# Last two groups of TensorE trace matmuls moved behind the two-turn loop, with a `MOSTLY = 12` wait added at the end of the `close` body

A Trainium2 kernel in Tile, reviewed for correctness before it was run.

## The reference

~~~python
import numpy as np
def setup_inputs():
    B, N = 8, 2176
    return {
        "a": np.random.randn(B, N, N).astype(np.float32),
        "b": np.random.randn(B, N, N).astype(np.float32),
    }
def reference(a, b):
    prod = np.matmul(a, b)
    traces = np.diagonal(prod, axis1=1, axis2=2).sum(axis=-1)
    return traces.astype(np.float32)
import numpy as _np_drawn
_drawn = setup_inputs
def setup_inputs():
    _np_drawn.random.seed(228853995)
    return _drawn()
~~~

## The kernel before

This version passed the check below.

~~~python
from contextlib import ExitStack
import concourse.bass as bass
import concourse.tile as tile
from concourse import mybir
from concourse.ordered_engine_set import OrderedEngineSet
from concourse._compat import with_exitstack
class Counted:
    def __init__(self, nc, name):
        self.sem, self.count = nc.alloc_semaphore(name), 0
    def by(self, ins, n=1):
        ins.then_inc(self.sem, n)
        self.count += n
        return self.count
@with_exitstack
def tile_matmul_trace_kernel(
    ctx: ExitStack,
    tc: tile.TileContext,
    a: bass.AP,
    b: bass.AP,
    out: bass.AP,
):
    nc = tc.nc
    P = 128
    BATCH, N, N2 = a.shape
    assert N == N2 and N % P == 0
    NT = N // P
    SIX, FIVE = 6, 5
    TWICE = 2 * SIX
    assert TWICE + FIVE == NT
    LAST = BATCH - 1
    FIRST = 2
    bf16 = mybir.dt.bfloat16
    f32 = mybir.dt.float32
    MUL, ADD = mybir.AluOpType.mult, mybir.AluOpType.add
    SLOTS = 3
    ON_TENSOR, TAKEN, CLOSE = 4, 5, 6
    SHARE = N - ON_TENSOR * P
    def sbuf(name, shape, dtype):
        return nc.alloc_sbuf_tensor(name, shape, dtype).ap()
    def psum(name, shape):
        return nc.alloc_psum_tensor(name, shape, f32).ap()
    at = sbuf("at", [P, NT, N], bf16)
    a_six = sbuf("a_six", [P, TWICE, N], bf16)
    rows_b = sbuf("rows_b", [P, NT, N], bf16)
    five, b_six = rows_b[:, 0:FIVE, :], rows_b[:, FIVE:, :]
    identity32 = sbuf("identity32", [P, P], f32)
    identity16 = sbuf("identity16", [P, P], bf16)
    ones = sbuf("ones", [P, 1], f32)
    sums = sbuf("sums", [P, TAKEN * BATCH], f32)
    late = sbuf("late", [P, 8], f32)
    diagonal = sbuf("diagonal", [P, P], bf16)
    result = sbuf("result", [P, BATCH], f32)
    slots = [psum(f"aT{k}", [P, 8, P]) for k in range(SLOTS)]
    trace_ps = psum("trace", [P, 4 * P])[:, 0:P]
    total = psum("total", [P, 4 * P])[0:1, 0:TAKEN * BATCH]
    groups = [(0, SIX, FIVE), (SIX * P, SIX, FIVE + SIX), (TWICE * P, FIVE, 0)]
    def tiles_of(rows, start, m):
        words = rows.bitcast(f32)
        dst = at[:, :, start:start + P * m].rearrange("q v (p r) -> q v p r", r=m)
        pairs, singles = [], []
        for first, bm, v in groups:
            if bm % 2 == 0:
                for t in range(bm // 2):
                    pairs.append((v + 2 * t, first // 2 + t, bm // 2))
            else:
                singles += [(v + r, first + r, bm) for r in range(bm)]
        for v, c0, step in pairs:
            yield (
                [(f32, r, words[:, r, c0:c0 + step * (P - 1) + 1:step]) for r in range(m)],
                dst[:, v:v + 2, :, :],
                lambda ps: ps[:, 0:m, :].bitcast(bf16).rearrange("q r (p s) -> q s p r", s=2),
            )
        each = 16 // m
        for at0 in range(0, len(singles), each):
            some = singles[at0:at0 + each]
            yield (
                [
                    (bf16, n * m + r, rows[:, r, c0:c0 + step * (P - 1) + 1:step])
                    for n, (_, c0, step) in enumerate(some) for r in range(m)
                ],
                dst[:, some[0][0]:some[0][0] + len(some), :, :],
                lambda ps, k=len(some): ps.bitcast(bf16).rearrange("q a b -> q (a b)")[
                    :, 0:k * m * P
                ].rearrange("q (n r p) -> q n p r", r=m, p=P),
            )
    six_tiles = [
        t for g in range(2)
        for t in tiles_of(a_six[:, g * SIX:(g + 1) * SIX, :], g * SIX * P, SIX)
    ]
    five_tiles = list(tiles_of(five, TWICE * P, FIVE))
    tiles = five_tiles + six_tiles
    EACH, HEAD = len(tiles), len(five_tiles)
    NECK = HEAD + len(six_tiles) // 2
    on_vector = [n for n in range(EACH) if n % 4 == 3]
    on_scalar = [n for n in range(EACH) if n not in on_vector]
    assert HEAD - 1 in on_vector and on_scalar[-1] == EACH - 1
    UPTO_HEAD = 1 + on_vector.index(HEAD - 1)
    def flat(t):
        return t.rearrange("p r k -> p (r k)")
    def six(src):
        return src[0:TWICE * P, :].rearrange("(g p r) k -> p g (r k)", g=2, r=SIX)
    def rows_of(src, start, m, r0, r1):
        return src[start:start + P * m, :].rearrange("(p r) k -> p (r k)", r=m)[:, r0 * N:r1 * N]
    by_twos = "p (g r) k -> p g (r k)"
    class Piece:
        def __init__(self, v0, v1, lo=0, hi=N):
            self.v0, self.v1, self.lo, self.hi = v0, v1, lo, hi
            start, m, base = next(g for g in groups if g[2] <= v0 < g[2] + g[1])
            r0, r1 = v0 - base, v1 - base
            assert r1 <= m and (v1 - v0 == 1 or (lo, hi) == (0, N))
            self.dst = flat(rows_b[:, v0:v1, :])[:, lo:hi + (v1 - v0 - 1) * N]
            src = b[LAST, start:start + P * m, :].rearrange("(p r) k -> p (r k)", r=m)
            self.src = src[:, r0 * N + lo:(r1 - 1) * N + hi]
    END = NT - 1
    pieces = [
        Piece(0, 5), Piece(5, 9), Piece(9, 11), Piece(11, 13), Piece(13, 14), Piece(14, 15),
        Piece(15, 16), Piece(END, NT, 6 * P, N), Piece(END, NT, 2 * P, 6 * P), Piece(END, NT, 0, 2 * P),
    ]
    whole = [piece for piece in pieces if piece.v1 < NT]
    long, middle, short = pieces[len(whole):]
    def counted(name):
        return Counted(nc, name)
    def semaphore(name):
        return nc.alloc_semaphore(name)
    d_a6, d_a5, d_b6, d_b5 = (counted(f"load_{x}") for x in ("a6", "a5", "b6", "b5"))
    d_a12, d_row = counted("load_a12"), counted("load_row")
    d_late = [counted(f"late{n}") for n in range(len(pieces))]
    zeros, ready, rounded = counted("zeros"), counted("ready"), counted("rounded")
    moved, clear = semaphore("moved"), semaphore("clear")
    for_scalar, for_vector = semaphore("for_scalar"), semaphore("for_vector")
    free = [semaphore(f"free{k}") for k in range(SLOTS)]
    uses = [len(range(k, EACH, SLOTS)) for k in range(SLOTS)]
    landed = semaphore("landed")
    scalar_done, vector_done = counted("scalar_done"), counted("vector_done")
    product, added = counted("product"), counted("added")
    parts, summed, resulted = counted("parts"), counted("summed"), counted("resulted")
    stored = counted("stored")
    gp, act, sp, dve, pe = nc.gpsimd, nc.scalar, nc.sync, nc.vector, nc.tensor
    words = flat(b_six[:, 0:2 * FIRST, :].bitcast(f32))
    def fetch(count, dst, src):
        count.by(gp.dma_start(out=dst, in_=src), 16)
    for r, issuer in enumerate((act, sp)):
        load = issuer.dma_start(
            out=words[:, r * N:(r + 1) * N], in_=rows_of(a[0], TWICE * P, FIVE, r, r + 1),
        )
        tc.no_tile_sem_insts.add(load.ins.name)
        d_row.by(load, 16)
    tc.close()
    tc.compile()
    fetch(d_a5, flat(five[:, FIRST:, :]), rows_of(a[0], TWICE * P, FIVE, FIRST, FIVE))
    fetch(d_a6, a_six.rearrange(by_twos, g=2), six(a[0]))
    for k in range(SLOTS):
        sp.sem_inc(free[k], 1 + uses[k])
    sp.sem_inc(clear)
    for n in range(BATCH):
        sp.wait_ge(d_a5.sem, 16 * (n + 1))
        if n == 0:
            sp.wait_ge(rounded.sem, 1)
        sp.sem_inc(moved)
        sp.wait_ge(d_a6.sem, 16 * (n + 1))
        sp.sem_inc(moved)
        if n == LAST:
            sp.wait_ge(d_a12.sem, 16)
        sp.sem_inc(moved)
    for k, piece in enumerate(whole):
        sp.wait_ge(d_late[k].sem, 16)
        sp.sem_inc(landed, piece.v1 - piece.v0)
    for n in range(BATCH):
        if n == 0:
            gp.wait_ge(zeros.sem, 2)
            for t in (identity32, identity16):
                ready.by(gp.affine_select(
                    out=t, in_=t, compare_op=mybir.AluOpType.not_equal, fill=1.0, base=0,
                    pattern=[[-1, P]], channel_multiplier=1,
                ))
        else:
            gp.wait_ge(product.sem, 2 * n - 1)
            fetch(d_a5, flat(five), rows_of(a[n], TWICE * P, FIVE, 0, FIVE))
            gp.wait_ge(scalar_done.sem, n)
            if n < LAST:
                fetch(d_a6, a_six.rearrange(by_twos, g=2), six(a[n]))
            else:
                for g, load in enumerate((d_a6, d_a12)):
                    fetch(
                        load, flat(a_six[:, g * SIX:(g + 1) * SIX, :]),
                        rows_of(a[n], g * SIX * P, SIX, 0, SIX),
                    )
        gp.wait_ge(for_vector, len(on_vector) * n + UPTO_HEAD)
        if n < LAST:
            fetch(d_b5, flat(five), rows_of(b[n], TWICE * P, FIVE, 0, FIVE))
            if n:
                gp.wait_ge(product.sem, 2 * n)
            fetch(d_b6, b_six.rearrange(by_twos, g=2), six(b[n]))
            continue
        for k, piece in enumerate(pieces):
            if k == 1:
                gp.wait_ge(product.sem, 2 * n)
            fetch(d_late[k], piece.dst, piece.src)
    act.wait_ge(d_row.sem, 16 * FIRST)
    rounded.by(act.copy(out=flat(five[:, 0:FIRST, :]), in_=words))
    with nc.Fori(0, BATCH, engines=OrderedEngineSet([act.engine])):
        act.wait_ge(clear, 1).then_inc(clear, -1)
        for k, t in enumerate(on_scalar):
            _, dst, view = tiles[t]
            act.wait_ge(for_scalar, 1 + k)
            ins = act.copy(out=dst, in_=view(slots[t % SLOTS]))
            ins.then_inc(free[t % SLOTS] if t != on_scalar[-1] else scalar_done.sem, 1)
        act.wait_ge(for_scalar, len(on_scalar)).then_inc(for_scalar, -len(on_scalar))
    ready.by(dve.memset(ones, 1.0))
    for t in (identity32, identity16):
        zeros.by(dve.memset(t, 0.0))
    zeros.by(dve.memset(diagonal, 0.0))
    dve.memset(sums, 0.0)
    def multiply_reduce(x, y, acc, out=None):
        return dve.tensor_tensor_reduce(
            out=x if out is None else out, in0=x, in1=y, scale=1.0, scalar=0.0,
            op0=MUL, op1=ADD, accum_out=acc,
        )
    once = nc.alloc_register(dve.engine, "once")
    dve.reg_mov(once, 1)
    with nc.Fori(
        0, dve.snap(once, min_val=1, max_val=BATCH), engines=OrderedEngineSet([dve.engine]),
        hint_back_edge=True,
    ):
        for n in range(BATCH):
            for k, t in enumerate(on_vector):
                _, dst, view = tiles[t]
                if k == 0 and n:
                    dve.wait_ge(product.sem, 2 * n).then_inc(clear, 1)
                dve.wait_ge(for_vector, len(on_vector) * n + k + 1)
                ins = dve.tensor_copy(out=dst, in_=view(slots[t % SLOTS]))
                if t != on_vector[-1]:
                    ins.then_inc(free[t % SLOTS], 1)
                else:
                    vector_done.by(ins)
            dve.wait_ge(vector_done.sem, n + 1).then_inc(free[on_vector[-1] % SLOTS], 1)
            dve.wait_ge(scalar_done.sem, n + 1).then_inc(free[on_scalar[-1] % SLOTS], 1)
            if n == LAST:
                continue
            for k, (load, t, v0) in enumerate(((d_b5, five, 0), (d_b6, b_six, FIVE))):
                dve.wait_ge(load.sem, 16 * (n + 1))
                product.by(multiply_reduce(
                    flat(at[:, v0:v0 + t.shape[1], :]), flat(t), sums[:, TAKEN * n + k:TAKEN * n + k + 1],
                ))
        taken = TAKEN * LAST
        for k, piece in enumerate(pieces):
            if piece is middle:
                continue
            if piece is whole[-1]:
                dve.wait_ge(parts.sem, k)
                parts.by(dve.reduce_sum(
                    out=sums[:, taken:taken + 1], in_=late[:, 0:k], axis=mybir.AxisListType.X,
                ))
            place = {whole[-1]: 1, long: 2, short: 3}.get(piece)
            acc = late[:, k:k + 1] if place is None else sums[:, taken + place:taken + place + 1]
            end = piece.hi if piece is short else N - CLOSE * P if piece is long else SHARE
            dve.wait_ge(d_late[k].sem, 16)
            x, y = (t[:, piece.v0:piece.v1, piece.lo:end] for t in (at, rows_b))
            parts.by(multiply_reduce(x, y, acc))
        dve.wait_ge(added.sem, 1)
        parts.by(multiply_reduce(identity32, trace_ps, sums[:, taken + 4:], out=diagonal))
        dve.wait_ge(summed.sem, 1)
        resulted.by(dve.reduce_sum(
            out=result[:1, :], in_=total.rearrange("o (b n) -> o b n", n=TAKEN),
            axis=mybir.AxisListType.X,
        ))
    alone = OrderedEngineSet([pe.engine])
    with nc.Fori(0, 2, engines=alone) as turn:
        fork = nc.cur_bb
        pe.br_eq(turn, 1, on_true="close", on_false="stream")
        with nc.body("close", valid_engines=alone):
            last = on_scalar[-1] % SLOTS
            pe.wait_ge(free[last], 1 + uses[last])
            pe.matmul(trace_ps, diagonal, diagonal, start=True, stop=False)
            x, y = flat(at), flat(rows_b)
            with nc.Fori(SHARE, SHARE + END * N, N, engines=alone) as first:
                pe.wait_ge(landed, 1).then_inc(landed, -1)
                for c in range(ON_TENSOR):
                    block = bass.ds(first + c * P, P)
                    pe.matmul(trace_ps, x[:, block], y[:, block], start=False, stop=False)
            for k, piece in enumerate(pieces):
                if piece in (long, middle):
                    pe.wait_ge(d_late[k].sem, 16)
                    for c in range(N - CLOSE * P if piece is long else piece.lo, piece.hi, P):
                        block = slice(END * N + c, END * N + c + P)
                        ins = pe.matmul(
                            trace_ps, x[:, block], y[:, block],
                            start=False, stop=piece is middle and c + P == piece.hi,
                        )
            added.by(ins)
            pe.br("meet")
        with nc.body("stream", valid_engines=alone):
            pe.wait_ge(ready.sem, 3)
            with nc.Fori(0, BATCH, engines=alone, hint_back_edge=True):
                for n, (moves, _, _) in enumerate(tiles):
                    use, k = divmod(n, SLOTS)
                    ps = slots[k]
                    if n == 0:
                        pe.wait_ge(moved, 1)
                    if use:
                        pe.wait_ge(free[k], 1 + use)
                    else:
                        pe.wait_ge(free[k], 1 + uses[k]).then_inc(free[k], -uses[k])
                    if n == HEAD:
                        pe.wait_ge(moved, 2)
                    elif n == NECK:
                        pe.wait_ge(moved, 3).then_inc(moved, -3)
                    for dtype, place, src in moves:
                        if dtype == f32:
                            last = pe.transpose(ps[:, place, :], src, identity32)
                        else:
                            ps16 = ps.bitcast(bf16).rearrange("q a b -> q (a b)")
                            last = pe.transpose(ps16[:, place * P:(place + 1) * P], src, identity16)
                    last.then_inc(for_vector if n in on_vector else for_scalar, 1)
            pe.br("meet")
        nc.switch_bb("meet", parent=fork)
    pe.wait_ge(parts.sem, len(whole) + 4)
    summed.by(pe.matmul(total, ones, sums, start=True, stop=True))
    sp.wait_ge(resulted.sem, 1)
    stored.by(sp.dma_start(
        out=out.rearrange("(a b) -> a b", a=1), in_=result[:1, :],
    ), 16)
    sp.wait_ge(stored.sem, 16)
_INS = ['a', 'b']
_OUTS = [((8,), 'float32')]
def kernel(**inputs):
    import numpy as _np
    import concourse.bacc as _bacc
    import concourse.tile as _tile
    from concourse import mybir as _mybir
    from concourse.bass_utils import run_bass_kernel_spmd as _run
    nc = _bacc.Bacc("TRN2", target_bir_lowering=False, num_devices=1)
    arrays, args = {}, []
    for name in _INS:
        a = _np.ascontiguousarray(inputs[name])
        if a.dtype.kind in "iu":
            a = a.astype(_np.int64)
        arrays[f"in_{name}_dram"] = a
        args.append(nc.dram_tensor(f"in_{name}_dram", a.shape, _mybir.dt.from_np(a.dtype), kind="ExternalInput").ap())
    for i, (shape, dtype) in enumerate(_OUTS):
        dt = _mybir.dt.from_np(_np.dtype(dtype))
        args.append(nc.dram_tensor(f"out_{i}_dram", shape, dt, kind="ExternalOutput").ap())
    with _tile.TileContext(nc) as tc:
        tile_matmul_trace_kernel(tc, *args)
    r = _run(nc, [arrays], core_ids=[0])
    got = tuple(r.results[0][f"out_{i}_dram"] for i in range(len(_OUTS)))
    return got[0]
~~~

## The change

The closing matmuls for the `long` and `middle` pieces of the last row block leave the `close` branch and become straight-line code after the `turn` loop. The branch to `meet` and the loop exit then no longer stand between these matmuls and the final `total` matmul. Inside the loop TensorE now waits only until most of the `long` piece has arrived, `pe.wait_ge(d_late[len(whole)].sem, MOSTLY)`. The exit branches are meant to overlap the rest of the transfer, and the full wait for 16 still stands before each group of matmuls.

~~~diff
--- before.py
+++ after.py
@@ -264,8 +264,9 @@
             out=result[:1, :], in_=total.rearrange("o (b n) -> o b n", n=TAKEN),
             axis=mybir.AxisListType.X,
         ))
     alone = OrderedEngineSet([pe.engine])
+    MOSTLY = 12
     with nc.Fori(0, 2, engines=alone) as turn:
         fork = nc.cur_bb
         pe.br_eq(turn, 1, on_true="close", on_false="stream")
         with nc.body("close", valid_engines=alone):
@@ -277,18 +278,9 @@
                 pe.wait_ge(landed, 1).then_inc(landed, -1)
                 for c in range(ON_TENSOR):
                     block = bass.ds(first + c * P, P)
                     pe.matmul(trace_ps, x[:, block], y[:, block], start=False, stop=False)
-            for k, piece in enumerate(pieces):
-                if piece in (long, middle):
-                    pe.wait_ge(d_late[k].sem, 16)
-                    for c in range(N - CLOSE * P if piece is long else piece.lo, piece.hi, P):
-                        block = slice(END * N + c, END * N + c + P)
-                        ins = pe.matmul(
-                            trace_ps, x[:, block], y[:, block],
-                            start=False, stop=piece is middle and c + P == piece.hi,
-                        )
-            added.by(ins)
+            pe.wait_ge(d_late[len(whole)].sem, MOSTLY)
             pe.br("meet")
         with nc.body("stream", valid_engines=alone):
             pe.wait_ge(ready.sem, 3)
             with nc.Fori(0, BATCH, engines=alone, hint_back_edge=True):
@@ -313,8 +305,18 @@
                             last = pe.transpose(ps16[:, place * P:(place + 1) * P], src, identity16)
                     last.then_inc(for_vector if n in on_vector else for_scalar, 1)
             pe.br("meet")
         nc.switch_bb("meet", parent=fork)
+    for k, piece in enumerate(pieces):
+        if piece in (long, middle):
+            pe.wait_ge(d_late[k].sem, 16)
+            for c in range(N - CLOSE * P if piece is long else piece.lo, piece.hi, P):
+                block = slice(END * N + c, END * N + c + P)
+                ins = pe.matmul(
+                    trace_ps, x[:, block], y[:, block],
+                    start=False, stop=piece is middle and c + P == piece.hi,
+                )
+    added.by(ins)
     pe.wait_ge(parts.sem, len(whole) + 4)
     summed.by(pe.matmul(total, ones, sums, start=True, stop=True))
     sp.wait_ge(resulted.sem, 1)
     stored.by(sp.dma_start(
~~~

## The check

The check is the build for the chip, then a run in the instruction-level simulator with its race detector on. The run must end, and the outputs must be finite and agree with the reference within bounds. The ways it can end:

A. it passes
B. a data race: two accesses to the same memory (SBUF, PSUM or DRAM) that nothing orders
C. a semaphore race: a wait that different increments can meet, or an increment or clear that is not ordered with a wait and can change what the wait sees
D. deadlock or hang: instructions wait on each other for ever, whether the build finds the cycle, the simulator stops, or the run times out
E. NaN or inf turns up in an output or on the way
F. wrong values: finite, but they differ from the reference by more than the check allows
G. a read of memory that was never written or still holds another tile's data, or an access out of bounds
H. the build refuses the kernel: no space, an operand or instruction that the hardware rules do not allow, or a check of the builder such as low-precision accumulation
I. the chip stops the program with an error

## The review, before the run

**Control flow.** `nc.Fori(0, 2)` takes `stream` on turn 0 and `close` on turn 1. Code after the loop runs once, as the old tail of `close` did. `added.by(ins)` therefore still adds exactly 1, and VectorE's `dve.wait_ge(added.sem, 1)` is met once. Program order on TensorE is unchanged: the opening `start=True` matmul, the `landed` loop, `long`, `middle`, then `total`.

**Names.** `x` and `y` are set in `close` to `flat(at)` and `flat(rows_b)`, and `stream` does not rebind them. `ins` is the last `middle` matmul when `added.by(ins)` runs. `pieces` has seven `whole` entries, so `d_late[len(whole)]` is `d_late[7]`, the `long` piece. The index is right.

**Data in `rows_b`.** GpSimd's DMAs write the pieces. TensorE reads `long` and `middle` only after `pe.wait_ge(d_late[k].sem, 16)`, which moved along with the matmuls. The value 12 guards no read, so stale data and wrong values are closed. The `at` operand is still ordered by `pe.wait_ge(free[last], 1 + uses[last])` earlier in the same engine's stream.

**PSUM `trace_ps`.** The group opens with `start=True` inside the loop and closes with `stop=True` after it. No other matmul writes that tensor in between; `total` is a separate full-bank tensor. VectorE reads `trace_ps` only after `added`, which is attached to the last matmul.

**Coverage.** `long` on TensorE runs from `N - CLOSE * P` = 1408 to 2176, six blocks. `middle` runs from 256 to 768, four blocks. VectorE takes 768 to 1408 and 0 to 256. The sum over the last row block is complete and unchanged.

**Deadlock.** GpSimd issues all ten late pieces. Its only waits there are on `for_vector` and, at `k == 1`, on `product`; neither depends on the moved matmuls. SP's `landed` increments total 16, equal to the 16 trips of the `first` loop. `parts` still reaches `len(whole) + 4` = 11: seven whole pieces, the partial sum, `long`, `short` and the trace. No cycle is added.

**Semaphore `d_late[7]`, the place of least trust.** One DMA raises it, through `count.by(gp.dma_start(...), 16)`. The Trainium skill's page "DMA: Bandwidth & Descriptors" says those 16 counts are separate +1 writes from up to 16 engines that finish independently, and that only the full 16 has a definite meaning.

A wait for 16 needs every one of them. A wait for 12 can be met by any 12 of 16 unordered increments, and the other four may land before or after TensorE passes. That is a wait which different increments can meet, although nothing is read on the strength of it.

The nearest existing pattern is `pe.wait_ge(landed, 1)` against increments of 5, 4 or 2. It does not settle the matter. All `landed` increments come from SP in program order, so the increment that satisfies each wait is determined. Every other wait on a DMA count in the kernel is a multiple of 16, and `d_row`, with two DMAs in flight, waits for the full 32.

The outcome turns on how the simulator posts DMA completion. If it adds 16 in one step, 12 is met by a single event and the version passes. If it posts per-engine increments, which is the only case in which 12 differs from 16 in timing, the detector has cause to report the wait itself. The later wait for 16 does not repair the earlier one.

**Build.** Shapes, dtypes and PSUM placement are unchanged. Straight-line PE code after the loop already existed. A refusal of the value 12 at build time is possible but unlikely.

Chances: A 0.42, B 0.02, C 0.49, D 0.02, E 0.005, F 0.01, G 0.01, H 0.02, I 0.005.

Forecast: C

## The result

The version failed with a semaphore race.

~~~text
SemaphoreRace: PE (I-511) waits for semaphore $113 late7 >= 12, which can be met part-way through Pool (I-219) (incremented it to 16): on hardware the wait may pass before all of it has landed.
~~~

## The repair

A later version passed the same check. Against the failing version:

~~~diff
--- before.py
+++ after.py
@@ -134,7 +134,8 @@
     scalar_done, vector_done = counted("scalar_done"), counted("vector_done")
     product, added = counted("product"), counted("added")
     parts, summed, resulted = counted("parts"), counted("summed"), counted("resulted")
-    stored = counted("stored")
+    stored, near = counted("stored"), counted("near")
+    SPAN = 11 * P
     gp, act, sp, dve, pe = nc.gpsimd, nc.scalar, nc.sync, nc.vector, nc.tensor
     words = flat(b_six[:, 0:2 * FIRST, :].bitcast(f32))
     def fetch(count, dst, src):
@@ -206,6 +207,8 @@
             ins = act.copy(out=dst, in_=view(slots[t % SLOTS]))
             ins.then_inc(free[t % SLOTS] if t != on_scalar[-1] else scalar_done.sem, 1)
         act.wait_ge(for_scalar, len(on_scalar)).then_inc(for_scalar, -len(on_scalar))
+    act.wait_ge(d_late[len(whole) - 1].sem, 16)
+    near.by(act.copy(out=a_six[:, 1, 0:SPAN], in_=a_six[:, 0, 0:SPAN]))
     ready.by(dve.memset(ones, 1.0))
     for t in (identity32, identity16):
         zeros.by(dve.memset(t, 0.0))
@@ -265,7 +268,6 @@
             axis=mybir.AxisListType.X,
         ))
     alone = OrderedEngineSet([pe.engine])
-    MOSTLY = 12
     with nc.Fori(0, 2, engines=alone) as turn:
         fork = nc.cur_bb
         pe.br_eq(turn, 1, on_true="close", on_false="stream")
@@ -279,7 +281,7 @@
                 for c in range(ON_TENSOR):
                     block = bass.ds(first + c * P, P)
                     pe.matmul(trace_ps, x[:, block], y[:, block], start=False, stop=False)
-            pe.wait_ge(d_late[len(whole)].sem, MOSTLY)
+            pe.wait_ge(near.sem, 1)
             pe.br("meet")
         with nc.body("stream", valid_engines=alone):
             pe.wait_ge(ready.sem, 3)
~~~

## Which parts matter

Each of these was run through the same check:

- only the part of the repair at lines 137 to 137 (from `stored = counted("stored")`) of the failing version: failed with a semaphore race, as before
- the repair without its part at lines 209 to 209 (from `ready.by(dve.memset(ones, 1.0))`) of the failing version: deadlocked ("DeadlockException: Deadlock detected! / simulate(): machine quiescent with 6 timeline(s) still parked — deadlock: /   core 0 I-455: parked on SemWait { wait: SyncWait { sync_type: semaphore, id: 130, ant_name: Some("added"), wait_mode: sem_ge_imm, wait_value: Some(1), wait_reg: None }, receive_overhead_ns: 7 }")
- the repair without its part at lines 268 to 268 (from `MOSTLY = 12`) of the failing version: passed the check

## Why

The fault is one line at the end of the `close` body, with its constant:

`MOSTLY = 12`
`pe.wait_ge(d_late[len(whole)].sem, MOSTLY)`

Seven of the ten pieces end before row `NT` = 17, so `len(whole)` is 7. `d_late[7]` is the semaphore created as `counted(f"late{n}")` with n = 7, the `late7` of the message. Its piece is `long`.

Only one instruction raises that semaphore: the DMA that GpSimd issues through `fetch(d_late[k], piece.dst, piece.src)` with k = 7. `fetch` attaches 16 to it with `count.by(gp.dma_start(out=dst, in_=src), 16)`. This is the Pool (I-219) that "incremented it to 16".

The Trainium skill's page "DMA: Bandwidth & Descriptors" says that on the GpSimd path 16 engines each post +1 and finish independently, and that only the full 16 means that all the data has landed. The value 12 lies strictly between 0 and 16. No instruction's completion corresponds to it, and it does not tell which bytes have landed. The checker reports exactly this: the wait "can be met part-way through" the DMA.

The later `pe.wait_ge(d_late[k].sem, 16)` does not clear the report. It protects the matmuls, but the earlier wait is judged as an event of its own.

In the repair, the hunk that replaces the wait by `pe.wait_ge(near.sem, 1)` removes the offending event. `near` is raised once, by 1, when a ScalarE copy completes, so the wait has one producer and one value. The ScalarE hunk supplies that increment. It waits for the full 16 of `d_late[len(whole) - 1]`, the last whole piece, and then copies `SPAN` = 1408 elements per partition between two rows of `a_six`. Nothing in the kernel reads the copied data. The copy's only effect on TensorE is when `near` rises.

The runs of parts agree:

- The hunk that only declares `near` and `SPAN` fails with the semaphore race as before, so the declarations cure nothing.
- Without the ScalarE hunk, nothing raises `near`. TensorE never leaves `close`, `added.by(ins)` is never reached, and a wait for `added` >= 1 is parked, as the deadlock message shows.
- Without the hunk that deletes `MOSTLY = 12`, the check passes. The constant is harmless once no wait uses it.

The race is therefore removed and not merely hidden: no wait in the repaired version asks for part of a DMA's count. What the new wait stands for is different, though. `near` says that the previous piece has landed and one copy has finished. It says nothing about how much of `long` has arrived. Correctness still rests on the waits for 16 before the matmuls.

Moving the matmuls behind the `turn` loop is not the fault, since the repaired version keeps the move and passes.

A smaller repair would be to delete the wait in `close` altogether, since nothing reads on the strength of it, or to wait there for 16. Both are not run. The evidence does not show the timing of any version. It also does not show how the simulator posts the 16 increments; the message speaks of what may happen "on hardware".

## On a chip

By the code, no wrong data would follow on a chip: between the wait for 12 and the first use of the `long` piece, TensorE only branches and leaves the loop, and `pe.wait_ge(d_late[k].sem, 16)` still stands before the matmuls. What the partial wait leaves open is the moment at which it passes, because the 16 increments arrive independently, as the Trainium skill's page "DMA: Bandwidth & Descriptors" says. No chip run is shown.

## The review in hindsight

The forecast was right, and it named the line and the cause. The deciding step was "A wait for 12 can be met by any 12 of 16 unordered increments", together with the remark that "The later wait for 16 does not repair the earlier one."

The real flaw is the hinge that left 0.42 on a pass: "The outcome turns on how the simulator posts DMA completion. If it adds 16 in one step, 12 is met by a single event and the version passes." That assumes the detector can judge only the increments the simulator itself makes. The message names a single instruction that "incremented it to 16" and objects because "on hardware the wait may pass before all of it has landed". That is a rule about a threshold inside one DMA's increment, and nothing in the message refers to the way in which the simulator posts it.

The review had already noted that every other wait on a DMA count in the kernel is a multiple of 16, and the skill page gives that rule directly. Those two facts supported more confidence than 0.49.

## What to carry to other kernels

For every wait on a semaphore that a DMA raises, check that the threshold falls on the end of a whole DMA: here 16 for one and 32 for two, not a value in between. Where two DMAs on one semaphore can be in flight together, check also that no wait takes 16 as the end of the first, because the second one's increments can fill the count. This holds even if the wait guards no read and a full wait follows it, because the checker reports the partial wait on its own. When such a wait is replaced by one on a new semaphore, make sure the instruction that raises it is added as well: here, leaving that part out gave a deadlock.
